# A change to a kernel

A Trainium2 kernel in Tile. Each change is traced through the code before it is run; then its result is given, and at the end why.

## The inputs

From the reference program:

~~~python
D_MODEL = 1024
BATCH = 1
SEQ = 1024
DEPTH = 1
HEAD_DIM = 64
BLOCK = 128
A_Q_HEADS = 16
A_KV_HEADS = 2
A_GROUP = A_Q_HEADS // A_KV_HEADS
A_WINDOW = 128
B_PATTERNS = ((128, 1), (512, 4), (2048, 16))
B_HEADS_PER_GROUP = 8
B_HEADS = B_HEADS_PER_GROUP * len(B_PATTERNS)
A_Q_W = A_Q_HEADS * HEAD_DIM
A_KV_W = A_KV_HEADS * HEAD_DIM
B_W = B_HEADS * HEAD_DIM
B_OUT_W = B_HEADS_PER_GROUP * HEAD_DIM
IN_W = A_Q_W + 2 * A_KV_W + 3 * B_W + 2 * D_MODEL
D_FF = -(-8 * D_MODEL // (3 * 256)) * 256
ROPE_THETA = 10000.0
LN_EPS = 1e-5
DEEPNORM_ALPHA = (2 * DEPTH) ** 0.25
DEEPNORM_BETA = (8 * DEPTH) ** -0.25
NEG_INF = -1e30
kernel_name = "hybrid_swa_sink_dilated_gated_deepnorm_adaln"
_drawn_inputs = setup_inputs
def setup_inputs(seed: int = 0) -> dict:
    key = jax.random.key(seed)
    ks = jax.random.split(key, 20)
    f32 = jnp.float32
    nrm = lambda k, shape, scale: jax.random.normal(k, shape, f32) * scale
    x = jax.random.normal(ks[0], (BATCH, SEQ, D_MODEL), f32)
    c = jax.random.normal(ks[1], (BATCH, D_MODEL), f32)
    offset = jax.random.randint(ks[2], (BATCH, 1), 0, 1024, dtype=jnp.int32)
    positions = offset + jnp.arange(SEQ, dtype=jnp.int32)[None, :]
    return {
        "x": x,
        "c": c,
        "positions": positions,
        "w_ada": nrm(ks[3], (DEPTH, D_MODEL, 6 * D_MODEL), 0.1 * D_MODEL ** -0.5),
        "b_ada": nrm(ks[4], (DEPTH, 6 * D_MODEL), 0.01),
        "w_in": nrm(ks[5], (DEPTH, D_MODEL, IN_W), D_MODEL ** -0.5),
        "sinks": nrm(ks[6], (DEPTH, A_Q_HEADS), 1.0),
        "w_branch_a": nrm(ks[7], (DEPTH, A_Q_W, D_MODEL), A_Q_W ** -0.5),
        "w_branch_b": nrm(ks[8], (DEPTH, B_OUT_W, D_MODEL), B_OUT_W ** -0.5),
        "w_o": nrm(ks[9], (DEPTH, D_MODEL, D_MODEL), DEEPNORM_BETA * D_MODEL ** -0.5),
        "ln1_g": 1.0 + nrm(ks[10], (DEPTH, D_MODEL), 0.02),
        "ln1_b": nrm(ks[11], (DEPTH, D_MODEL), 0.02),
        "w_gate_up": nrm(ks[12], (DEPTH, D_MODEL, 2 * D_FF), D_MODEL ** -0.5),
        "w_down": nrm(ks[13], (DEPTH, D_FF, D_MODEL), DEEPNORM_BETA * D_FF ** -0.5),
        "ln2_g": 1.0 + nrm(ks[14], (DEPTH, D_MODEL), 0.02),
        "ln2_b": nrm(ks[15], (DEPTH, D_MODEL), 0.02),
    }
def setup_inputs(seed=0):
    import zlib
    import numpy as np
    out = dict(_drawn_inputs(seed))
    spreads = {}
    factors = {'b_ada': 7.675,
     'sinks': 8.0,
     'ln1_g': 2.804,
     'ln1_b': 2.72,
     'ln2_g': 2.873,
     'ln2_b': 2.865}
    for name, (base, spread) in spreads.items():
        noise = np.random.default_rng([zlib.crc32(name.encode()), seed]).standard_normal(out[name].shape)
        drawn = base * np.exp(spread * noise) if base else spread * noise
        out[name] = __import__('jax').numpy.asarray(drawn.astype(out[name].dtype))
    for name, factor in factors.items():
        out[name] = (out[name] * factor).astype(out[name].dtype)
    return out
~~~

## The kernel

This version passes the check below. Parts that the changes do not touch are left out, as marked.

~~~python
import math
from contextlib import ExitStack
import numpy as np
import concourse.bass as bass
import concourse.tile as tile
from concourse import mybir
from concourse._compat import with_exitstack
F32 = mybir.dt.float32
F32R = mybir.dt.float32r
I32 = mybir.dt.int32
AF = mybir.ActivationFunctionType
OP = mybir.AluOpType
PSUM = bass.MemoryType.PSUM
DRAM = bass.MemoryType.DRAM
P = 128
T = 1024
D = 1024
KC = D // P
HD = 64
NB = T // P
TH = T // 2
A_PAIRS = 8
B_PAIRS = 4
B_DIL = (1, 4, 16)
D_FF = 2816
NF = D_FF // P
# ... lines 27 to 34 left out
class Weights:
# ... lines 36 to 39 left out
    def add(self, src, kh, scale=None, dest=None):
        self.jobs.append((src, kh, scale, dest))
    def send(self):
        while self.sent < min(len(self.jobs) if self.limit is None else self.limit, len(self.done) + self.ahead):
            raw = self.pool.tile([P, 512], F32, name="w_raw", tag="w_raw", bufs=self.ahead)
            self.nc.sync.dma_start(raw, self.jobs[self.sent][0])
            self.raws[self.sent] = raw
# ... lines 47 to 49 left out
        if scale is not None and i not in self.scaled:
            self.nc.gpsimd.tensor_tensor(self.raws[i], self.raws[i], scale(), op=OP.mult)
            self.scaled.add(i)
    def step(self):
# ... lines 54 to 58 left out
        _, kh, _, dest = self.jobs[i]
        raw = self.raws.pop(i)
        if dest is None:
            hi, lo = [self.pool.tile([P, 512], F32R, name=s, tag=s, bufs=4) for s in ("w_hi", "w_lo")]
        else:
            hi, lo = dest()
        self.nc.scalar.activation(hi, raw, AF.Copy)
        self.nc.vector.tensor_tensor(lo, raw, hi, op=OP.subtract)
        self.done.append((hi, lo, kh))
        self.send()
    def prepare(self, pieces):
        while len(self.done) < min(self.used + pieces, len(self.jobs)):
# ... lines 71 to 78 left out
H0, H1 = slice(0, 512), slice(512, 1024)
PRODUCTS = ("b11", "b21", "t2", "t1", "t3", "b22", "t4")
class Pairs:
    def __init__(self, nc, pool, wpool, source):
        self.nc, self.pool, self.wpool, self.source = nc, pool, wpool, source
        self.raws, self.sums, self.first, self.ready = {}, {}, {}, []
# ... lines 85 to 88 left out
    def first_load(self, p):
        self.first[p] = []
        for h in (H0, H1):
            raw = self.wpool.tile([P, TH], F32, name="w_raw", tag="w_raw", bufs=3)
            self.nc.sync.dma_start(raw, self.source(p, 0)[:, h])
            self.first[p].append(raw)
    def add(self, p, step, own=None):
        r1, r2 = self.raws[p]
        tt = self.nc.gpsimd.tensor_tensor
        if step == 0:
            self.sums[p] = own or [self.pool.tile([P, TH], F32, name=n, bufs=1) for n in ("s1", "s2")]
            tt(self.sums[p][0], r2[:, H0], r2[:, H1], op=OP.add)
        elif step == 1:
            tt(self.sums[p][1], self.sums[p][0], r1[:, H0], op=OP.subtract)
        elif step == 2:
            tt(r2[:, H0], r1[:, H0], r2[:, H0], op=OP.subtract)
        else:
            tt(r1[:, H1], r1[:, H1], self.sums[p][1], op=OP.subtract)
    def weights(self, p, i):
        if self.first.get(p):
            return self.first[p].pop(0)
        r1, r2 = self.raws[p]
        return (lambda: r1[:, H0], lambda: r1[:, H1], lambda: self.sums[p][1], lambda: self.sums[p][0],
                lambda: r2[:, H0], lambda: r1[:, H1], lambda: r2[:, H1])[i]()
    def split(self, p, i):
        hi, lo = [self.wpool.tile([P, 512], F32R, name=s, tag=s, bufs=4) for s in ("w_hi", "w_lo")]
        src = self.weights(p, i)
        self.nc.scalar.activation(hi, src, AF.Copy)
        self.nc.vector.tensor_tensor(lo, src, hi, op=OP.subtract)
        self.ready.append((hi, lo))
@with_exitstack
def decoder_layer(ctx: ExitStack, tc: tile.TileContext, I, out, dbg=None):
# ... lines 121 to 123 left out
    wpool = ctx.enter_context(tc.tile_pool(name="wpool", bufs=2))
    bigu = ctx.enter_context(tc.tile_pool(name="bigu", bufs=8))
    dram = ctx.enter_context(tc.tile_pool(name="dram", bufs=1, space=DRAM))
    ctx.enter_context(tc.manual_schedule())
    c_raw = const.tile([P, KC], F32, name="c_raw")
    nc.sync.dma_start(c_raw, I["c"])
    b_pp = const.tile([P, 48], F32, name="b_pp")
    ident = const.tile([P, P], F32, name="ident")
    nc.scalar.dma_start(ident, I["k_ident"])
    ones_r = const.tile([P, P], F32R, name="ones")
    ones = ones_r.bitcast(F32)
    def split(hi, lo, src):
        nc.scalar.activation(hi, src, AF.Copy)
        nc.vector.tensor_tensor(lo, src, hi, op=OP.subtract)
# ... lines 138 to 142 left out
    def wide(name, pool, parts=((0, 0), (0, 1), (1, 0), (1, 1))):
        ts = {(s, t, k): pool.tile([P, 4, TH], F32R, name=f"{name}{s}{t}{k}", tag="big")
              for t, k in parts for s in range(2)}
        return (lambda s, t, k: ts[s, t, k // 4][:, k % 4]), ts
    u, u_t = wide("u", bigu, ((1, 0), (0, 0), (0, 1), (1, 1)))
# ... lines 148 to 150 left out
    def mac(ps, w, m, first, last):
        nc.tensor.matmul(ps, w[0], m[0], start=first, stop=False)
        nc.tensor.matmul(ps, w[0], m[1], start=False, stop=False)
        nc.tensor.matmul(ps, w[1], m[0], start=False, stop=last)
    ws = Weights(nc, wpool)
# ... lines 156 to 161 left out
    for e in (46 + lead_gate_dc, *range(EARLY, 46)):
        add_chunk(I["w_in"][e], 2, 4)
    for dc in tail_gates:
        add_chunk(I["w_in"][46 + dc], 2, 4)
    steps = [(b, dc) for b in range(3) for dc in range(KC)]
    branch_w = [I["w_branch_a"][0], I["w_branch_a"][1], I["w_branch_b"]]
    gate_pairs = ((0, 1), (2, 7), (8, 9), (10, 11), (12, 13), (14, 15))
    EARLY_PAIRS = 4
    for x, _ in gate_pairs[:EARLY_PAIRS]:
        add_chunk(I["w_in"][46 + x], 2, 4)
# ... lines 172 to 174 left out
    late, pools = {}, {"bigu": bigu}
    def pair_dest(store, key, pool, name):
        def dest():
            if key not in store:
                store[key] = [pools[pool(key)].tile([P, 2, D], F32R, name=name, tag="big"), 0]
            hl, c = store[key]
            store[key][1] += 1
            return hl[:, 0, c * 512:(c + 1) * 512], hl[:, 1, c * 512:(c + 1) * 512]
        return dest
    for eh in range(2):
        for kp in range(4):
            add_chunk(I["w_o"][eh, kp], 2, 1, lambda eh=eh: gates[2][:, eh * 512:(eh + 1) * 512],
                      pair_dest(late, kp, lambda kp: "low", "o_hl") if eh else None)
# ... lines 188 to 208 left out
    h_d = dram.tile([NF, P, T], F32, name="h_d")
    hs_d = dram.tile([NF // 2, 4, P, TH], F32, name="hs_d")
    wt2_d = dram.tile([NF // 2, 4, P, TH], F32, name="wt2_d")
# ... lines 212 to 214 left out
    with tc.tile_pool(name="pro", bufs=2) as pro:
# ... lines 216 to 219 left out
        def fetch(j):
            wa_t[j] = pro.tile([P, 2, D], F32, name="wa", bufs=4)
            xt_t[j] = pro.tile([P, T], F32, name="xt", bufs=4)
            if j == KC - 1:
                nc.sync.dma_start(xt_t[j], I["xT"][j])
            for s in range(2):
                nc.sync.dma_start(wa_t[j][:, s], I["w_ada_m"][j][:, s * D:(s + 1) * D])
            if j < KC - 1:
                nc.sync.dma_start(xt_t[j], I["xT"][j])
        HEAD = slice(0, 2 * P), slice(2 * P, T)
        def fetch_early(e, *parts):
            if e not in raw_t:
                raw_t[e] = pro.tile([P, T], F32, name="e_raw", bufs=NE)
            for c in [HEAD[x] for x in parts] or [slice(0, T)]:
                nc.sync.dma_start(raw_t[e][:, c], I["w_in"][early_src[e]][:, c])
        nc.sync.dma_start(b_pp, I["b_ada_pp"])
# ... lines 236 to 246 left out
        nc.sync.dma_start(freq, I["k_freq"])
        nc.sync.dma_start(sin_t.bitcast(I32), I["positions"].to_broadcast([P, T]))
# ... lines 249 to 254 left out
        pc = [ps_t.tile([P, TH], F32, name="pt") for _ in range(2)]
# ... lines 256 to 264 left out
        def ada_sum(j, ss=(0, 1)):
            if j == 0:
                nc.vector.tensor_scalar(b_pp[:, 8:16], b_pp[:, 8:16], 1.0, None, op0=OP.add)
                raw = pro.tile([P, 2], F32, name="mod_raw", bufs=1)
            mod_t[j] = mods[j]
            for h in range(2 if j == 0 else 1):
                c = slice(h * TH, (h + 1) * TH) if j == 0 else slice(0, D)
                for s in ss:
                    nc.vector.tensor_tensor_reduce(
                        out=wa_t[j][:, s, c], in0=wa_t[j][:, s, c], in1=c_all[:, c], scale=1.0,
                        scalar=raw[:, s:s + 1] if h else b_pp[:, 8 * s + j:8 * s + j + 1], op0=OP.mult, op1=OP.add,
                        accum_out=(raw if j == 0 and h == 0 else mod_t[j])[:, s:s + 1])
# ... lines 277 to 292 left out
        def first_macs(j):
# ... lines 294 to 301 left out
            def low(e, k):
                mms(e, k, 0, 1)
            steps = [(high, x) for x in todo] + [(low, x) for x in todo]
# ... lines 305 to 309 left out
            hh, lh, hl = (0, 0), (1, 0), (0, 1)
            if j == 0:
                for e, t, x in ([(e, 0, hh) for e in range(3)] + [(0, 0, lh), (0, 0, hl), (3, 0, hh)]
                                + [(e, 0, x) for x in (lh, hl) for e in (1, 2)] + [(e, 1, hh) for e in range(NE)]
                                + [(e, 1, lh) for e in range(3)] + [(3, 0, lh), (3, 0, hl), (3, 1, lh)]
                                + [(e, 1, hl) for e in range(NE)]):
                    one(e, t, *x)
                return
            if j == 2:
                for es, x in ((range(NE), hh), (range(2), lh), (range(NE), hl), (range(2, NE), lh)):
# ... lines 320 to 343 left out
        def early_high(j, part=None):
            if j not in early_w:
# ... lines 346 to 349 left out
                early[j] = [pool.tile([P, TH], F32, name=("pj", "s", "po", "pt")[j]) for _ in range(2)]
            c = slice(0, T) if part is None else HEAD[part]
            nc.scalar.activation(low_t["e", j][0][:, c], raw_t[j][:, c], AF.Copy)
        def early_low(j, part=None):
            c = slice(0, T) if part is None else HEAD[part]
            hi, lo = low_t["e", j]
            nc.vector.tensor_tensor(lo[:, c], raw_t[j][:, c], hi[:, c], op=OP.subtract)
# ... lines 357 to 371 left out
        for j in range(KC):
            if j + 4 < KC:
                fetch(j + 4)
            if j == 3:
                for n, t_ in (("k_mask", mask), ("k_mask_c", mask_c)):
                    nc.sync.dma_start(t_, I[n])
                nc.sync.dma_start(sinks, I["sinks"].to_broadcast([P, 16]))
# ... lines 379 to 391 left out
            if j in (4, 5):
                next(tables)
            if j == KC - 2:
                next(tables)
            if 0 < j < KC - 1:
                ada_sum(j + 1)
            if j == KC - 1:
                next(tables)
# ... lines 400 to 408 left out
        for _ in tables:
# ... lines 410 to 414 left out
    def soon(n, fn):
        later.append([n, fn])
# ... lines 417 to 422 left out
    def flush():
        while later:
            tick()
    def gemm_u(ps, w, steps=(1, 5)):
# ... lines 427 to 435 left out
    def project(e, evacuate):
        if e in early:
            ps = early.pop(e)
# ... lines 439 to 442 left out
        ps = [ps_pj.tile([P, TH], F32, name="pj") for _ in range(2)]
# ... lines 444 to 467 left out
    def q_stacks(e, r, box):
        def stack(res, h):
# ... lines 470 to 473 left out
            box.setdefault("q", []).append(q)
# ... lines 475 to 478 left out
    def k_stacks(e, r, box):
        def stack(res, h):
# ... lines 481 to 487 left out
            box.setdefault("kh", []).append(kh)
            box.setdefault("kl", []).append(kl)
# ... lines 490 to 507 left out
    def scores(un, qr):
# ... lines 509 to 512 left out
        pss = [ps_s.tile([P, 2, 2, P], F32, name="s") for _ in range(2)]
        blocks = [(i, 2 * qr + i, 0 if prev(2 * qr + i) else 1) for i in range(2)]
        for i, b, lo in blocks:
            for h in range(2):
                for n, ks in enumerate((khs, kls)):
                    nc.tensor.matmul(pss[h][:, i, lo:], box["q"][h][:, b * P:(b + 1) * P],
                                     ks[h][:, (b - 1 + lo) * P:(b + 1) * P], start=i == 0 and n == 0,
                                     stop=i == 1 and n == 1, skip_group_check=True)
        for h in range(2):
            for i, b, lo in blocks:
                nc.vector.tensor_tensor_reduce(
                    out=probs[:, h, i, lo:], in0=pss[h][:, i, lo:], in1=un["mask"][:, lo:], scale=-QS,
# ... lines 525 to 533 left out
    def slots_of(un, b0, b1):
        slots = []
        for b in range(b0, b1):
            if un["prev"](b):
                slots.append((b, b - 1))
            slots.append((b, b))
        return slots
    def turn_probs(un, qr):
        probs, half = un.pop(("probs", qr)), qr // 2
# ... lines 543 to 557 left out
    def weigh(un, half):
        slots = slots_of(un, 4 * half, 4 * half + 4)
        jobs, i = [], 0
        while i < len(slots):
            b, kb = slots[i]
            n = 2 if i + 1 < len(slots) and slots[i + 1][1] == kb else 1
            jobs.append((kb, i, n, (b - 4 * half) * P))
            i += n
        po = ps_o.tile([P, TH], F32, name="po")
        pts = un.pop(("pts", half))
# ... lines 568 to 596 left out
    def send_sums(p):
        es = sums.pop(("es", p))
# ... lines 599 to 603 left out
    def fetch_bcast(key, src):
        last = key in [(B_PAIRS - 1, g) for g in range(3)]
        wb = att.tile([P, T], F32, name="vt" if last else "wb", bufs=1)
# ... lines 607 to 609 left out
    def scale_a(p):
        o = outs.pop(p)
        nc.vector.tensor_tensor(o, o, sums.pop(p), op=OP.mult)
# ... lines 613 to 633 left out
    def combine_weights(p):
        buf = sums.pop(p)
# ... lines 636 to 646 left out
    def combine_apply(p, g):
        og, o0, r = outs[p, g], outs[p, 0], B_DIL[g]
        nc.vector.tensor_tensor(og, og, sums.pop((p, g)), op=OP.mult)
# ... lines 650 to 659 left out
    for p in range(B_PAIRS):
        for g in range(3):
            units.append({"b": (p, g), "box": {}, "prev": see_prev[g], "mask": masks[g]})
    for p in range(A_PAIRS):
        units.append({"a": p, "kv": p // 4, "box": {}, "prev": see_prev[0], "mask": mask_a,
# ... lines 665 to 667 left out
        nc.scalar.activation(dst, ps, AF.Tanh, scale=0.5)
        nc.vector.tensor_scalar(dst, dst, 0.5, 0.5, op0=OP.mult, op1=OP.add)
    def act_sigmoid(dst, ps):
        nc.scalar.activation(dst, ps, AF.Tanh, scale=0.5)
        nc.scalar.activation(dst, dst, AF.Copy, bias=0.5, scale=0.5)
    def stream():
# ... lines 674 to 689 left out
        for dc in tail_gates:
            last = dc == tail_gates[-1]
            g = att.tile([P, T], F32, name="vt" if last else "r", bufs=1)
            sigmoid = act_sigmoid if last else sigmoid_half
            yield from project(46 + dc, lambda t, ps: sigmoid(g[:, t * TH:(t + 1) * TH], ps))
            (nc.gpsimd if last else nc.sync).dma_start(ga_d[dc], g)
# ... lines 696 to 699 left out
    def pump(upto):
        while progress[0] < min(upto, total):
            next(flow)
# ... lines 703 to 706 left out
    def tasks(n, i):
        last = unit(n - 1)
        if "b" in last and i == 0:
            send_stats(last)
            if last["b"][1] == 2:
                combine_load(last["b"][0])
        parts = (combine_shares, combine_weights, lambda p: fetch_bcast((p, 0), wt_d[p, 0]))
        if "b" in last and last["b"][1] == 2 and i > (last["b"][0] == B_PAIRS - 1):
            parts[i - 1 - (last["b"][0] == B_PAIRS - 1)](last["b"][0])
        if "a" in last and i == 2:
            send_sums(last["a"])
        if "a" in last and i == 3 and last["a"] < A_PAIRS - 1:
            fetch_bcast(last["a"], wa_d[last["a"]])
        last = unit(n - 2)
        if last.get("b", (0, 0))[1] == 2:
            p = last["b"][0]
# ... lines 723 to 726 left out
        if "a" in last and i == 1 and last["a"] < A_PAIRS - 1:
            scale_a(last["a"])
# ... lines 729 to 733 left out
    def input_sums(k, c, i):
        cols = slice(c * 256, (c + 1) * 256)
        if i == 0:
            sums["x", c] = buf = att.tile([P, T], F32, name=("cst", "wb")[c], bufs=1)
            for h in range(2):
                nc.sync.dma_start(buf[:, h * TH:(h + 1) * TH].rearrange("p (t c) -> p t c", t=2),
                                  I["xT"][k + 4 * h].rearrange("p (t c) -> p t c", t=2)[:, :, cols])
# ... lines 741 to 756 left out
    gate_banks = early.pop(NE - 1)
    pump(1)
    g_early = att.tile([P, T], F32, name="cst", bufs=1)
    for t, ps in enumerate(gate_banks):
# ... lines 761 to 768 left out
        at = lambda x: pump(min(int(start + (stop - start) * (i + x) / 4), total - 1))
# ... lines 770 to 793 left out
    for _ in flow:
# ... lines 795 to 803 left out
    pools["low"] = low = ctx.enter_context(tc.tile_pool(name="low", bufs=6, reuse_waits="tile"))
    ph2b = ExitStack()
    mix = ph2b.enter_context(tc.tile_pool(name="mix", bufs=2, reuse_waits="tile"))
# ... lines 807 to 810 left out
    def send_parts(upto):
        while o_sent[0] < min(upto, len(o_src)) and len(o_raws) < 2:
            raw = mix.tile([P, T], F32, name="o_raw", bufs=2)
            nc.sync.dma_start(raw, o_src[o_sent[0]])
            o_raws.append(raw)
            o_sent[0] += 1
    last_wb = []
    def o_part(pool):
        raw = o_raws.pop(0)
        p = o_made[0]
        if p == A_PAIRS - 1:
            nc.vector.tensor_tensor(raw, raw, last_wb.pop(), op=OP.mult)
        hl = pool.tile([P, 2, T], F32R, name="o_hl", tag="big")
        split(hl[:, 0], hl[:, 1], raw)
        o_made[0] += 1
        send_parts(len(o_src))
        return hl
    def fetch_last():
# ... lines 829 to 831 left out
        last_wb.append(wb)
    shsc = misc.tile([P, 2, KC], F32, name="shsc")
    def ada_steps():
        for m in (2, 3, 4):
            acc = mix.tile([P, T], F32, name="acc", bufs=1)
            raws = {}
            for k in range(KC + 1):
                if k < KC:
                    raws[k] = mix.tile([P, T], F32, name="a_raw", bufs=2)
                    nc.sync.dma_start(raws[k], I["w_ada"][k * P:(k + 1) * P, m * D:(m + 1) * D])
# ... lines 842 to 847 left out
            if m == 2:
                gt = mix.tile([P, T], F32, name="gate2", bufs=1)
                nc.sync.dma_start(gt, I["b_ada"][:, m * D:(m + 1) * D].to_broadcast([P, D]))
                hl = [mix.tile([P, T], F32R, name="a_hl", tag="a_raw", bufs=2) for _ in range(2)]
                split(*hl, acc)
                yield
                yield
                for t in range(2):
                    s = slice(t * TH, (t + 1) * TH)
                    ps = ps_2.tile([P, TH], F32, name="p2")
                    for x in range(2):
                        nc.tensor.matmul(ps, ones_r, hl[x][:, s], start=x == 0, stop=x == 1)
# ... lines 860 to 871 left out
    B = {}
    def operand(name, pool):
        B[name] = [pool.tile([P, 4, TH], F32R, name=f"{name}{s}", tag="big") for s in ("h", "l")]
    def split_to(name, k, src, eng=None):
        hi, lo = B[name]
        nc.scalar.activation(hi[:, k], src, AF.Copy)
        (eng or nc.vector).tensor_tensor(lo[:, k], src, hi[:, k], op=OP.subtract)
    def product(pieces, ps, i, first, between=None):
        hi, lo = pieces.ready.pop(0)
        b = B[PRODUCTS[i]]
        for k in range(4):
# ... lines 883 to 885 left out
            for n, (w, m) in enumerate(((hi, b[0]), (hi, b[1]), (lo, b[0]))):
                nc.tensor.matmul(ps, w[:, c], m[:, k], start=first and k == 0 and n == 0, stop=k == 3 and n == 2,
                                 skip_group_check=True)
    gw = Pairs(nc, gp, wpool, lambda p, s: I["w_in"][46 + gate_pairs[p][s]])
    for name, t, k in (("b11", 0, 0), ("b21", 0, 1), ("b22", 1, 1)):
        B[name] = [u_t[s, t, k] for s in range(2)]
    for name in ("t2", "t1", "t3"):
        operand(name, low)
    operand("t4", bigu)
# ... lines 895 to 897 left out
    def load_sums(pool, tag, n):
        for _ in range(n):
            name, k = t_todo.pop(0)
            raw = pool.tile([P, 2, TH], F32, name="xs", tag=tag, bufs=2)
            nc.sync.dma_start(raw, t_d[T_AT[name], k:k + 2].rearrange("k p c -> p k c"))
            t_raw.append((name, slice(k, k + 2), raw))
    def next_sums(n):
        for _ in range(n):
            if t_raw:
                split_to(*t_raw.pop(0))
    def piece():
        ws.step()
        gw.ready.append(ws.done[ws.used][:2])
        ws.used += 1
    load_sums(mix, "o_raw", 2)
    load_sums(mix, "a_raw", 2)
    acc, gated = {}, {}
    done, stored = [], []
    def after():
# ... lines 917 to 919 left out
        for tile, x, t, tanh in done:
# ... lines 921 to 923 left out
            stored.append(lambda tile=tile, x=x, t=t: nc.sync.dma_start(ga_d[x][:, t * TH:(t + 1) * TH], tile))
        done.clear()
    def early_gate(p):
        gated[p] = mix.tile([P, TH], F32, name="gy", tag="half", bufs=4)
        nc.scalar.activation(gated[p], acc[p][0], AF.Copy)
        nc.vector.tensor_tensor(gated[p], gated[p], acc[p].pop(1), op=OP.add)
        done.append((gated[p], gate_pairs[p][0], 0, True))
    jobs = [(p, i) for p in range(len(gate_pairs)) for i in range(2 if p < EARLY_PAIRS else 0, 7)]
    prepared = [0]
    def prepare(upto):
        while prepared[0] < min(upto, len(jobs)):
# ... lines 935 to 937 left out
            gw.split(p, i)
            prepared[0] += 1
    for _ in range(ws.used, len(ws.done)):
        gw.ready.append(ws.done[ws.used][:2])
        ws.used += 1
    for n in range(2 * EARLY_PAIRS):
        p, i = divmod(n, 2)
        acc.setdefault(p, []).append(ps_2.tile([P, TH], F32, name="p2"))
        product(gw, acc[p][i], i, True)
        while len(gw.ready) < min(3, 2 * EARLY_PAIRS - 1 - n):
# ... lines 948 to 963 left out
    def gate_pair(p, i, x, ps, g):
        first, second = gate_pairs[p]
# ... lines 966 to 968 left out
        elif i == 1:
            nc.vector.tensor_tensor(g["c11"], g["c11"], x, op=OP.add)
            done.append((g["c11"], first, 0, True))
        elif i == 2:
            g["gt"] = mix.tile([P, T], F32, name="gt", bufs=2)
            nc.scalar.activation(g["gt"][:, H0], x, AF.Copy)
        elif i == 3:
            g["sx"] = gp.tile([P, T], F32, name="sx", bufs=1)
            nc.scalar.activation(g["sx"][:, H0], x, AF.Copy)
        elif i == 4:
            nc.scalar.activation(g["sx"][:, H1], x, AF.Copy)
            nc.gpsimd.tensor_tensor(g["sx"][:, H1], g["sx"][:, H1], g["sx"][:, H0], op=OP.add)
        elif i == 5:
            nc.vector.tensor_tensor(g["gt"][:, H0], g["gt"][:, H0], x, op=OP.add)
            done.append((g["sx"][:, H1], second, 1, True))
            done.append((g["gt"][:, H0], first, 1, True))
        else:
            nc.scalar.activation(g["gt"][:, H1], x, AF.Tanh, scale=0.5)
            done.append((g["gt"][:, H1], second, 0, False))
    parts = []
    n = 0
    for p in range(len(gate_pairs)):
        ps = dict(zip("ab", acc[p])) if p in acc else {}
        g, last = {}, p == len(gate_pairs) - 1
        for i in range(7):
# ... lines 994 to 1005 left out
            if i in (2, 3, 4) and not last:
# ... lines 1007 to 1009 left out
            if last:
# ... lines 1011 to 1014 left out
                if 2 <= i < 6:
                    parts.append(o_part(bigu))
                if i >= 4:
                    ws.step()
            elif p and i in (1, 2, 4, 6) or (p == 1 and i == 3):
                next(ada, None)
# ... lines 1021 to 1024 left out
    merged = [zp.tile([P, 4, T], F32, name="zt", tag="zt") for _ in range(2)]
# ... lines 1026 to 1042 left out
    def split_merged(dcs):
        for dc in dcs:
            for t in range(2):
                split(mg(0, t, dc), mg(1, t, dc), mrg(dc, t))
# ... lines 1047 to 1049 left out
    for i, (b, dc) in enumerate(steps):
# ... lines 1051 to 1053 left out
        ps = [ps_2.tile([P, TH], F32, name="p2") for _ in range(2)]
# ... lines 1055 to 1065 left out
        if (b == 0 and 2 <= dc < 6) or (b == 1 and dc in (3, 5)):
            following.append(o_part(low))
        if b == 1 and dc == KC - 1:
            following += [o_part(low) for _ in range(2)]
# ... lines 1070 to 1073 left out
        next(ada, None)
        fetch_gate(i + 1)
        if i == 2 * KC + 1:
            mg, _ = wide("m", bigu)
# ... lines 1078 to 1080 left out
    for _ in ada:
        pass
    B.clear()
    def norm_params(n):
        gb = misc.tile([P, 2, D], F32, name="gb", tag="gb")
        for i, s in enumerate("gb"):
            nc.sync.dma_start(gb[:, i], I[f"ln{n}_{s}"].to_broadcast([P, D]))
# ... lines 1088 to 1093 left out
    def moments(tb):
        mv = misc.tile([P, 2], F32, name="bmv", bufs=3)
        nc.vector.bn_aggr(mv, bst.pop(tb))
# ... lines 1097 to 1109 left out
    def norm_shared(tb, gb, dst):
        z = zrow(tb)
        mv, rs = moments(tb)
        yield
        nc.vector.reciprocal(rs[:, 0:1], rs[:, 0:1])
        nc.vector.scalar_tensor_tensor(rs[:, 1:2], mv[:, 0:1], -1.0, rs[:, 0:1], op0=OP.mult, op1=OP.mult)
        nc.scalar.activation(z, z, AF.Identity, bias=rs[:, 1:2], scale=rs[:, 0:1])
        yield
        nc.vector.tensor_tensor(z, z, gb[:, 0], op=OP.mult)
        nc.vector.tensor_tensor(z, z, gb[:, 1], op=OP.add)
        nc.sync.dma_start(dst[tb * P:(tb + 1) * P], z)
    zt = [zp.tile([P, 4, T], F32, name="zt", tag="zt") for _ in range(2)]
# ... lines 1122 to 1127 left out
    def fetch_x(tb, eh, pool):
        xr_t[tb, eh] = pool.tile([P, 512], F32, name="xr", tag="half" if eh == 0 else "r", bufs=XB[eh])
        nc.sync.dma_start(xr_t[tb, eh], I["x"][tb * P:(tb + 1) * P, eh * 512:(eh + 1) * 512])
    def fetch_pair(tb, tag):
        pair = mix.tile([P, T], F32, name="xr2", tag=tag, bufs=2)
        for i in range(2):
            xr_t[tb + i, 0] = pair[:, i * 512:(i + 1) * 512]
            nc.sync.dma_start(xr_t[tb + i, 0], I["x"][(tb + i) * P:(tb + i + 1) * P, :512])
    def residual(ps, tb, eh):
        nc.vector.scalar_tensor_tensor(zrow(tb)[:, eh * 512:(eh + 1) * 512], xr_t.pop((tb, eh)), ALPHA, ps,
                                       op0=OP.mult, op1=OP.add)
    banks = [ps_2.tile([P, TH], F32, name="p2") for _ in range(NB)]
# ... lines 1140 to 1153 left out
    w_late = [ws.take(2) for _ in range(4)]
    ps2x.close()
    ph2b.close()
    gx = ctx.enter_context(tc.tile_pool(name="gx", bufs=2, side="right", reuse_waits="tile"))
# ... lines 1158 to 1162 left out
    nc.sync.dma_start(lnpp.rearrange("p a b -> p (a b)"), I["ln1_pp"])
# ... lines 1164 to 1182 left out
    raw11 = low.tile([P, 4, TH], F32, name="raw11", tag="big")
    raw21 = x2p.tile([P, 4, TH], F32, name="raw21")
    def early_input(dc):
        name, raw, k = ("b11", raw11, dc) if dc < 4 else ("b21", raw21, dc - 4)
        if name not in B:
            operand(name, bigu)
        turned(raw[:, k], 0, dc)
        split_to(name, k, raw[:, k], nc.gpsimd)
    gu = Pairs(nc, gx, wpool, lambda p, s: I["w_gate_up"][s * NF + p])
# ... lines 1192 to 1196 left out
    for tb in range(NB):
        half_stats(tb, 0)
        ps = ps_f.tile([P, TH], F32, name="pf")
        for k in range(KC):
            mac(ps, m_blk(k, tb), w_late[k // 2](k % 2), k == 0, k == KC - 1)
            if k in INPUT_AT.get(tb, ()):
                early_input(next(input_dc))
# ... lines 1204 to 1208 left out
        if tb in (1, 2):
            gu.load(tb - 1)
            for step in range(3):
                gu.add(tb - 1, step, [spare[:, 1], gx.tile([P, TH], F32, name="s3", bufs=1)] if tb == 2 and step == 0 else None)
        if tb in (3, 4):
            gu.split(tb - 3, 0)
            gu.split(tb - 3, 1)
# ... lines 1216 to 1219 left out
    for name, pool in (("t2", bigu), ("t1", bigu), ("t3", low), ("b22", low)):
        operand(name, pool)
    raw_t2 = low.tile([P, 4, TH], F32, name="raw_t2", tag="big")
# ... lines 1223 to 1231 left out
    def late_rest(name, ks=range(4)):
        if name not in B:
            operand(name, low)
# ... lines 1235 to 1237 left out
    def early_gate(p):
        gated[p] = spare[:, 0] if p == 1 else wpool.tile([P, TH], F32, name="w_raw", tag="w_raw", bufs=3)
        nc.scalar.activation(gated[p], acc[p][0], AF.Copy)
        nc.vector.tensor_tensor(gated[p], gated[p], acc[p].pop(1), op=OP.add)
    opening = [(p, i) for p in range(EARLY_PAIRS) for i in range(2)] + [(0, 2), (0, 3), (0, 4)]
    for n, (p, i) in enumerate(opening[:-3]):
        acc.setdefault(p, []).append(ps_f.tile([P, TH], F32, name="pf"))
# ... lines 1245 to 1248 left out
        if n:
            gu.split(*opening[n + 3])
# ... lines 1251 to 1261 left out
    jobs = [(p, i) for p in range(NF) for i in range(2 if p < EARLY_PAIRS else 0, 7)]
    prepared = [3]
    def g_prepare(upto):
        while prepared[0] < min(upto, len(jobs)):
# ... lines 1266 to 1268 left out
            gu.split(p, i)
            prepared[0] += 1
    def last_ada():
        acc5 = misc.tile([P, T], F32, name="gate5", bufs=1)
        for k in range(KC):
            raw = ev.tile([P, T], F32, name="a_raw", bufs=1)
            nc.scalar.dma_start(raw, I["w_ada"][k * P:(k + 1) * P, 5 * D:])
            yield
            yield
            yield
            if k == 0:
                nc.vector.tensor_scalar(acc5, raw, c_act[:, 0:1], None, op0=OP.mult)
            else:
                nc.vector.scalar_tensor_tensor(acc5, raw, c_act[:, k:k + 1], acc5, op0=OP.mult, op1=OP.add)
            yield
        hl = [ev.tile([P, T], F32R, name=n, tag=n, bufs=1) for n in ("a_raw", "a_lo")]
        split(*hl, acc5)
        yield
        nc.sync.dma_start(acc5, I["b_ada"][:, 5 * D:].to_broadcast([P, D]))
        yield
        for t in range(2):
            s = slice(t * TH, (t + 1) * TH)
            ps = ps_x.tile([P, TH], F32, name="px")
            for x in range(2):
                nc.tensor.matmul(ps, ones_r, hl[x][:, s], start=x == 0, stop=x == 1)
            nc.vector.tensor_tensor(acc5[:, s], ps, acc5[:, s], op=OP.add)
        nc.vector.tensor_scalar(acc5, acc5, 1.0, None, op0=OP.add)
        gates[5] = acc5
    ada = last_ada()
    NP = NF // 2
    ORDER = (0, 1, 2, 3, 5, 4, 6)
    sets = [(kind, j) for kind in "wh" for j in range(NP)]
    def sum_set(kind, j, x, y):
        queue = nc.gpsimd if (kind, j) == ("h", NP - 1) else nc.scalar
        for i, halves in enumerate((x, y)):
            f = 2 * j + i
            src = I["w_down"][f * P:(f + 1) * P, :] if kind == "w" else h_d[f]
            for t in range(2):
                queue.dma_start(halves[t], src[:, t * TH:(t + 1) * TH])
        for _ in range(5):
            yield
        (x0, x1), (y0, y1) = x, y
        tt = nc.vector.tensor_tensor
        while not granted():
            yield
        if kind == "w":
            tt(x0, x1, x0, op=OP.subtract)
            tt(x1, y1, x1, op=OP.subtract)
            yield
            while not granted():
                yield
            tt(y1, y1, x0, op=OP.subtract)
            tt(y0, y0, y1, op=OP.subtract)
        else:
            tt(y1, x1, y1, op=OP.add)
            tt(x1, x0, x1, op=OP.subtract)
            yield
            while not granted():
                yield
            tt(x0, y1, x0, op=OP.subtract)
            tt(y0, y0, x0, op=OP.subtract)
        yield
        yield
        for i, tile in enumerate((x0, x1, y0, y1)):
            nc.sync.dma_start((wt2_d if kind == "w" else hs_d)[j, i], tile)
        for _ in range(5):
            yield
    lanes, slot = [None] * 3, [False]
    def granted():
        free, slot[0] = slot[0], False
        return free
    def lane_tiles(lane):
        if lane == 0:
            tiles = [wpool.tile([P, TH], F32, name="w_raw", tag="w_raw", bufs=3) for _ in range(3)]
            tiles.append(gx.tile([P, TH], F32, name="s3", bufs=1))
            return tiles[:2], tiles[2:]
        if lane == 1:
            tiles = [ev.tile([P, T], F32, name=n, tag=n, bufs=1) for n in ("a_raw", "a_lo")]
        else:
            gb = misc.tile([P, 2, D], F32, name="gb", tag="gb")
            tiles = [gb[:, 0], gb[:, 1]]
        return [[x[:, H0], x[:, H1]] for x in tiles]
    def sums_ahead(p, i):
        slot[0] = p == NF or i in (0, 5, 6)
        for lane, first in enumerate(((4, 0), (8, 0), (4, 3))):
            if lanes[lane] and next(lanes[lane], "end") == "end":
                lanes[lane] = None
            if (not lanes[lane] and (p, i) > first and p < (20, NF + 1, 19)[lane] and sets
# ... lines 1357 to 1399 stand in the diff
        ps = dict(zip("ab", acc.pop(p))) if p in acc else {}
        if p == 1:
            x2_ctx.close()
            ev = ctx.enter_context(tc.tile_pool(name="ev", bufs=1, side="right", reuse_waits="tile"))
        s, g = {}, [None, None]
        def kept(name):
            if p:
                return ev.tile([P, TH], F32, name=name, bufs=4 if name == "g" else 1)
            return x2p.tile([P, TH], F32, name="r", tag="r", bufs=6)
        for i in range(7):
            if (p, i) in jobs:
                g_prepare(n + 3)
            if (p, i) == (0, 5):
                early_gate(3)
            bank = "abacaca"[i]
            if bank not in ps and (p, i) in jobs:
                ps[bank] = ps_f.tile([P, TH], F32, name="pf")
            if (p, i) in jobs:
                product(gu, ps[bank], i, i in (0, 1, 3))
                n += 1
            x = ps.get(bank)
            if i in (0, 2):
                g[i // 2] = gated.get(p) if i == 0 else None
                if not g[i // 2]:
                    g[i // 2] = kept("g")
                    nc.scalar.activation(g[i // 2], x, AF.Copy)
            if (p, i) == (0, 2):
                g_prepare(4)
                late_rest("t4")
            if i in (3, 4):
                s[i] = kept(f"c{i}")
                nc.scalar.activation(s[i], x, AF.Copy)
            if i in (1, 5):
                t = i // 5
                if t or p not in gated:
                    nc.vector.tensor_tensor(g[t], g[t], x, op=OP.add)
                if t or p:
                    nc.scalar.activation(g[t], g[t], AF.Silu)
            if i == 4:
                nc.gpsimd.tensor_tensor(s[4], s[4], s[3], op=OP.add)
            if i == 6:
                nc.vector.tensor_tensor(g[0], g[0], x, op=OP.mult)
                nc.vector.tensor_tensor(g[1], g[1], s[4], op=OP.mult)
                for t in range(2):
                    nc.sync.dma_start(h_d[p][:, t * TH:(t + 1) * TH], g[t])
            if (p, i) == (0, 4):
                nc.scalar.activation(g[0], g[0], AF.Silu)
            if p + 1 < NF:
                if i == 5 and p + 2 < NF:
                    gu.load(p + 2)
                if i in (2, 3, 4) and p:
                    gu.add(p + 1, i - 2)
            else:
                if i == 0:
                    dn_load(2)
                if i >= 3:
                    dn_prepare(2 * i - 4, 4)
            sums_ahead(p, i)
# ... lines 1458 to 1466 stand in the diff
        tmp = ev.tile([P, TH], F32, name="g", bufs=4)
        nc.vector.tensor_tensor(tmp, ps, gates[5][:, es], op=OP.mult)
        nc.vector.scalar_tensor_tensor(z, z, ALPHA if first else 1.0, tmp, op0=OP.mult, op1=OP.add)
# ... lines 1470 to 1476 stand in the diff
        bst[tb] = st8[:, tb * 12:(tb + 1) * 12].rearrange("p (a b) -> p a b", a=2)
    bank_a = [ps_f.tile([P, TH], F32, name="pf") for _ in range(4)]
    bank, norms = None, []
    def norm_steps():
        norms[:] = [x for x in norms if next(x, "end") != "end"]
    for n, i in enumerate(ORDER[:-1]):
        if i in (1, 3):
            bank = [(ps_f, ps_x)[t // 2].tile([P, TH], F32, name=("pf", "px")[t // 2]) for t in range(4)]
        ps = bank if i % 2 else bank_a
        tb0, eh, first = {0: (0, 0, True), 1: (0, 0, False), 2: (0, 1, True), 3: (4, 1, True), 4: (4, 1, False),
                          5: (0, 1, False)}[i]
# ... lines 1488 to 1494 stand in the diff
            norm_steps()
            if (n, j) in GAINS:
                gain(*GAINS[n, j], gb1)
            if (n, j) == (4, 9):
                gb2 = norm_params(2)
            if i == 4 and j in (2, 4, 6):
                norms.append(norm_shared(j // 2 - 1, gb2, out))
                norm_steps()
        for t in range(4):
            for j in range(shared, NP):
                dn_mac(ps[t], n * NP + j, t, i in (0, 1, 3) and j == 0, j == NP - 1)
            dn_add(tb0 + t, eh, ps[t], first)
# ... lines 1507 to 1527 stand in the diff
def _layout(a):
    x = a["x"][0]
    w_in = a["w_in"][0]
    half = np.arange(HD // 2)
    perm = np.concatenate([half[:16], half[:16] + 32, half[16:], half[16:] + 32])
    def rot(w):
        return w.reshape(D, -1, HD)[:, :, perm].reshape(D, -1)
    qa, ka, va, qb, kb, vb, ga, gb = np.split(w_in, np.cumsum([1024, 128, 128, 1536, 1536, 1536, 1024]), axis=1)
    cols = []
    for p in range(B_PAIRS):
        for g in range(3):
            c = slice(g * 512 + p * P, g * 512 + (p + 1) * P)
            cols += [rot(kb[:, c]), vb[:, c], rot(qb[:, c])]
    cols += [rot(qa[:, :P]), va, rot(ka), rot(qa[:, P:]), ga, gb]
    wa = a["w_ada"][0]
    wb = a["w_branch_a"][0]
    i = np.arange(P)[:, None]
    j = np.arange(P)[None, :]
    cur, strict, incl = i >= j, j > i, j >= i
    bias = lambda m: np.where(m, 0.0, NEG).astype(np.float32)
    lane = np.arange(P) % HD
    fi = 16 * (lane // 32) + lane % 16
    freq = np.stack([(10000.0 ** (-fi / 32.0)), np.where(lane % 32 < 16, -1.0, 1.0),
                     np.full(P, np.pi / 2)], 1).astype(np.float32)
    f = np.ascontiguousarray
    return {
        "x": x,
        "xT": f(x.T.reshape(KC, P, T)),
        "c": f(a["c"][0].reshape(KC, P).T),
        "positions": a["positions"],
        "w_ada_m": f(wa[:, :2 * D].reshape(D, 2, KC, P).transpose(2, 3, 1, 0).reshape(KC, P, 2 * D)),
        "w_ada": wa,
        "b_ada": a["b_ada"],
        "b_ada_pp": f(a["b_ada"][0].reshape(48, P).T),
        "w_in": _chunks(np.concatenate(cols, axis=1), KC),
        "sinks": a["sinks"],
        "w_branch_a": f(np.stack([_chunks(wb[:512], 4), _chunks(wb[512:], 4)])),
        "w_branch_b": _chunks(a["w_branch_b"][0], 4),
        "w_o": f(a["w_o"][0].reshape(4, 2, P, 2, 512).transpose(3, 0, 2, 1, 4).reshape(2, 4, P, 1024)),
        "ln1_g": a["ln1_g"], "ln1_b": a["ln1_b"],
        "ln1_pp": f(np.concatenate([a["ln1_g"][0].reshape(KC, P).T, a["ln1_b"][0].reshape(KC, P).T], axis=1)),
        "w_gate_up": _chunks(a["w_gate_up"][0], KC),
        "w_down": a["w_down"][0],
        "ln2_g": a["ln2_g"], "ln2_b": a["ln2_b"],
        "k_ident": np.eye(P, dtype=np.float32),
        "k_mask": f(np.stack([bias(strict), bias(incl), bias(cur)], 1)),
        "k_mask_c": bias(cur & (i // 64 == j // 64)),
        "k_freq": f(freq),
    }
def kernel(**inputs):
    import concourse.bacc as bacc
    from concourse.bass_utils import run_bass_kernel_spmd
    arrays = _layout({k: np.asarray(v) for k, v in inputs.items()})
    nc = bacc.Bacc("TRN2", target_bir_lowering=False, num_devices=1, dynamic_dma_scratch_size=2048)
    feed, aps = {}, {}
    for name, a in arrays.items():
        a = np.ascontiguousarray(a)
        feed[f"in_{name}"] = a
        aps[name] = nc.dram_tensor(f"in_{name}", a.shape, mybir.dt.from_np(a.dtype), kind="ExternalInput").ap()
    out = nc.dram_tensor("out", (T, D), F32, kind="ExternalOutput").ap()
    with tile.TileContext(nc) as tc:
        decoder_layer(tc, aps, out)
    r = run_bass_kernel_spmd(nc, [feed], core_ids=[0])
    return r.results[0]["out"].reshape(1, T, D)
~~~

## The check

Each version is built for the chip and then run in the instruction-level simulator with its race detector on. The run must end, and the outputs must be finite and agree with the reference within bounds. A version can fail by a data race, a semaphore race, a deadlock, NaN or inf, wrong values, a read of memory that it has not written, or a refusal by the build. The simulator fills memory that was never written with NaN and refuses most reads of bytes that still belong to an earlier tile. Tile gives a tile its slot at its first write; tiles of one tag take their slots in the order in which the code first writes them, while other ready work may be reordered; a deadlock over slots is found when the kernel is built. The race detector takes semaphore waits and drains, with what follows from them, as order. Queue order serves between TensorE's matmuls and transposes, except in the row-tile case below; on another engine it does not order a compute instruction's write after an earlier compute instruction's read, whatever the distance. It also counts as data races, when nothing orders them, two engines on one PSUM bank and 32-partition quadrant, reads included; two matmuls from different row tiles of one tiling mode into one bank and quadrant; and two Pool instructions in which different Q7 cores both read or both write the same 16 partitions, the cores being counted from each operand's start partition. A wait on an engine's compute instruction covers its earlier compute instructions. Most reads of SBUF or PSUM bytes last written under another tensor's name are refused, padding included.

## Change 1, to the kernel above

~~~diff
--- before.py
+++ after.py
@@ -1357,43 +1357,44 @@
                     and (sets[0][0] == "w" or 2 * sets[0][1] + 1 < p - (p < NF and i < 3))):
                 lanes[lane] = sum_set(*sets.pop(0), *lane_tiles(lane))
                 next(lanes[lane])
-    dn_raw, dn_op = {}, {}
+    dn_raw, dn_op, loaded = {}, {}, [0]
     DN = 7 * NP
+    raw_places = ["r2", "r1"] * 2
+    def raw_place(u):
+        if u == 12:
+            raw_places[:0] = ["w_hi", "w_lo"] * 2
+        if u == 28:
+            raw_places[:0] = ["a_raw", "a_lo"]
+        place = raw_places.pop(0)
+        raw_places.append(place)
+        if place[0] == "w":
+            return [wpool.tile([P, 512], F32, name="dnw", tag=place, bufs=4) for _ in range(2)]
+        pool, bufs = (gx, 2) if place[0] == "r" else (ev, 1)
+        raw = pool.tile([P, 2, TH], F32, name="dn", tag=place, bufs=bufs)
+        return [raw[:, 0], raw[:, 1], raw]
     def dn_load(upto):
-        while len(dn_raw) < min(upto, DN):
-            u = len(dn_raw)
+        while loaded[0] < min(upto, DN):
+            u = loaded[0]
+            loaded[0] += 1
             i, j = ORDER[u // NP], u % NP
-            raw = gx.tile([P, 2, TH], F32, name="dn", tag="r1" if u % 2 else "r2", bufs=2)
-            dn_raw[u] = raw
+            raw = dn_raw[u] = raw_place(u)
             f = 2 * j + (i in (1, 5, 6))
             rows = slice(f * P, (f + 1) * P)
-            nc.sync.dma_start(raw[:, 0], {0: h_d[f][:, H0], 1: h_d[f][:, H0], 2: hs_d[j, 0], 3: hs_d[j, 3], 4: hs_d[j, 1],
+            nc.sync.dma_start(raw[0], {0: h_d[f][:, H0], 1: h_d[f][:, H0], 2: hs_d[j, 0], 3: hs_d[j, 3], 4: hs_d[j, 1],
                                           5: hs_d[j, 2], 6: h_d[f][:, H1]}[i])
-            nc.sync.dma_start(raw[:, 1], {0: I["w_down"][rows, H0], 1: I["w_down"][rows, H0], 2: wt2_d[j, 3], 3: wt2_d[j, 0],
+            nc.sync.dma_start(raw[1], {0: I["w_down"][rows, H0], 1: I["w_down"][rows, H0], 2: wt2_d[j, 3], 3: wt2_d[j, 0],
                                           4: wt2_d[j, 1], 5: I["w_down"][rows, H1], 6: wt2_d[j, 2]}[i])
-    places = ["bigu"] * 8 + ["low"] * 6 + ["w"] * 2
-    def dn_place(u):
-        if u == 33:
-            places.insert(0, "a")
-        place = places.pop(0)
-        places.append(place)
-        if place == "w":
-            hi, lo = [[wpool.tile([P, 512], F32R, name=s, tag=s, bufs=4) for _ in range(2)] for s in ("w_hi", "w_lo")]
-            for i in range(2):
-                split(hi[i], lo[i], dn_raw[u][:, i])
-            return hi, lo
-        if place == "a":
-            hl = [ev.tile([P, 2, TH], F32R, name=n, tag=n, bufs=1) for n in ("a_raw", "a_lo")]
-        else:
-            op = pools[place].tile([P, 2, 2, TH], F32R, name="dn", tag="big")
-            hl = [op[:, x] for x in range(2)]
-        split(*hl, dn_raw[u])
-        return [[x[:, i] for i in range(2)] for x in hl]
     def dn_prepare(upto, ahead):
         while len(dn_op) < min(upto, DN):
             u = len(dn_op)
             dn_load(u + 1)
-            dn_op[u] = dn_place(u)
+            op = dn_op[u] = pools["bigu" if u % 14 < 8 else "low"].tile([P, 2, 2, TH], F32R, name="dn", tag="big")
+            raw = dn_raw.pop(u)
+            if len(raw) == 3:
+                split(op[:, 0], op[:, 1], raw[2])
+            else:
+                for i in range(2):
+                    split(op[:, 0, i], op[:, 1, i], raw[i])
             dn_load(u + 1 + ahead)
     n = 0
     for p in range(NF):
@@ -1458,9 +1459,7 @@
             if p > 1:
                 next(ada, None)
     gb1 = norm_params(1)
-    GAINS = {(0, 3): (0, 0), (0, 5): (1, 0), (0, 7): (2, 0), (0, 9): (3, 0), (1, 5): (0, 1), (1, 7): (1, 1),
-             (2, 3): (2, 1), (2, 5): (3, 1), (2, 7): (4, 1), (2, 9): (5, 1), (3, 3): (6, 1), (3, 5): (7, 1),
-             (4, 2): (4, 0), (4, 4): (5, 0), (4, 6): (6, 0), (4, 8): (7, 0)}
+    GAINS = {(n, (2 if n == 3 else 3) + t * (1 if n == 3 else 2)): (t + n // 2 * 4, (n + 1) // 2 % 2) for n in range(4) for t in range(4)}
     def dn_add(tb, eh, ps, first):
         es = slice(eh * 512, (eh + 1) * 512)
         z = zrow(tb)[:, es]
@@ -1470,7 +1469,7 @@
     def dn_mac(ps, u, t, first, last):
         op, c = dn_op[u], slice(t * P, (t + 1) * P)
         for n, (x, y) in enumerate(((0, 0), (0, 1), (1, 0))):
-            nc.tensor.matmul(ps, op[x][0][:, c], op[y][1], start=first and n == 0, stop=last and n == 2,
+            nc.tensor.matmul(ps, op[:, x, 0, c], op[:, y, 1], start=first and n == 0, stop=last and n == 2,
                              skip_group_check=True)
     st8 = gx.tile([P, TH], F32, name="s3", bufs=1)
     for tb in range(NB):
@@ -1488,7 +1487,7 @@
         shared = NP - 3 if i in (3, 4) else NP
         for j in range(shared):
             u = n * NP + j
-            dn_prepare(u + (12 if u < 3 else 14 if u < 22 else 15), 4)
+            dn_prepare(u + 13, 9)
             for t in range(4):
                 dn_mac(ps[t], u, t, i in (0, 1, 3) and j == 0, j == NP - 1)
             sums_ahead(NF, 1)
@@ -1507,21 +1506,25 @@
             if not first:
                 half_stats(tb0 + t, eh)
             if shared < NP:
-                dn_prepare(n * NP + shared + 15 + t, 4)
+                dn_prepare(n * NP + 21 + min(t, 1), 9)
                 norm_steps()
-    norms.append(norm_shared(3, gb2, out))
+                if (i, t) == (4, 0):
+                    norms.append(norm_shared(3, gb2, out))
     for t in range(4):
         for j in range(NP):
             dn_mac(bank_a[t], 6 * NP + j, t, False, j == NP - 1)
-        for _ in range(3):
+        if t in (0, 3):
             norm_steps()
         dn_add(4 + t, 0, bank_a[t], True)
         half_stats(4 + t, 0)
         if t == 3:
             norm_quick(7, gb2, out)
         else:
-            norms.append(norm_shared(4 + t, gb2, out))
+            x = norm_shared(4 + t, gb2, out)
+            next(x)
+            next(x)
             norm_steps()
+            norms.append(x)
 def _chunks(w, kc):
     n = w.shape[1] // P
     return np.ascontiguousarray(w.reshape(kc, P, n, P).transpose(2, 1, 0, 3).reshape(n, P, kc * P))
~~~

### Trace

1. Hunks in order.
 - Loader: `raw_place` picks raw buffers from gx `r2`/`r1`, wpool `w_hi`/`w_lo` (from index 12) and ev `a_raw`/`a_lo` (from index 28). `dn_place` is removed, and operands live only in bigu (8) and low (6) under tag `big`.
 - `GAINS` becomes a comprehension.
 - `dn_mac` indexes one [P,2,2,TH] tile.
 - The main loop calls `dn_prepare(u + 13, 9)`, and the `shared < NP` loop uses `n * NP + 21 + min(t, 1)`.
 - `norm_shared(3)` starts at (4,0), and the last four norms are stepped by hand.

2. `GAINS`, by hand.
 - n=0: keys j=3,5,7,9 give (0..3, 0).
 - n=1: the same j give (0..3, 1).
 - n=2: (4..7, 1).
 - n=3: j=2..5 give (4..7, 0), and `shared` is 8 there, so all four keys are reached.
 - First `dn_add` uses: n=0 needs (0..3,0), n=2 needs (0..3,1), n=3 needs (4..7,1), and the final loop needs (4..7,0). Each gain comes earlier in the code, once, for all 16 pairs. The new table is sound.

3. Operand shape. `op[:, x, 0, c]` is 128 columns of F32R for the stationary side, and `op[:, y, 1]` is 512 columns for the moving side. Output is one bank. `split(op[:, 0], op[:, 1], raw[2])` covers [P,2,TH] on both sides, and the two-tile branch splits halves of 512. These are legal.

4. Operand slots. `u % 14 < 8` gives bigu 8 and low 6. At iteration u the last operand made is u+12, which reuses the slot of u-2, whose matmuls are already in the code. In n=3 (i=3), after j=7, u=40, operands reach 52. The t loop asks for 54 at t=0 and 55 after, so operand 53 reuses 39 and 54 reuses 40. Operands 41..43 are still needed and untouched. For n=5 the last shared u is 62, upto 75 then 76 and 77. Operand 75 reuses 61, 76 reuses 62, neither pending. No cycle here.

5. Raw slots, first trips. At (21,3..6) `dn_prepare(2 * i - 4, 4)` makes operands 0..7 and loads up to index 11. At u=0, operand 8 calls `dn_load(18)`: indices 12..15 take `w_hi`,`w_lo`,`w_hi`,`w_lo` (two tiles each, four bufs per tag), 16 takes `r2`, 17 takes `r1`. Index 17 reuses the slot of index 9, which is split only in the next trip. Does that close a cycle? The load waits on nc.sync, while split 9 runs on ScalarE and VectorE from data already requested earlier on sync. Nothing in split 9 needs load 17, so this is a stall only. The last `w_hi`/`w_lo` users, the `gu.split` tiles, are all consumed before this loop.

6. When is index 28, the first `a_raw`, loaded? `dn_load(op + 1 + 9)` reaches index 28 at op=19, and op=19 is made when `u + 13 >= 20`, so at u=7 (n=0, j=7). Previously tag `a_raw` was taken by operand 33 at u=20 (`u + 14 >= 34`). So it moves 13 iterations earlier, and lane 1 of the sums uses the same bufs=1 tags. Who holds them at u=7?

7. Lane 1 timing. For `("h", 9)` the condition `2 * 9 + 1 < p - (p < NF and i < 3)` needs (20,3) or later, and lanes 0 and 2 stop at p<20 and p<19, so only lane 1 can take it.
 - Start at (20,3) at the earliest. Five yields carry it to (21,1). `granted()` opens only at i in (0,5,6), so first ops are at (21,5), second at (21,6).
 - The u=0 call is the second trailing yield, and the stores come in the u=1 call.
 - Five yields (u=1..5) follow, and the generator ends at u=6.
 - A start at (20,6) gives the same grants.
 - In the same u=6 call `("h", 10)` starts (21 < 22), and `lane_tiles(1)` makes new `a_raw` and `a_lo` tiles, filled at once by `queue = nc.gpsimd`.

8. `("h", 10)` started at u=6 with slot open each call: yields through u=10, first ops at u=11, second ops at u=12, the second trailing yield at u=13, and `nc.sync.dma_start(... hs_d)[j, i], tile)` in the u=14 call. This agrees with the old code: it loaded `hs_d[10, 0]` (index 32) at u=15 and took `a_raw` at u=20, both just after u=14.

9. Following step 6 with that. At u=7 `dn_load` makes a `dn` tile with tag `a_raw`, bufs=1, and writes it with `nc.sync.dma_start(raw[0], ...)`. The slot belongs to the h10 tile, which is still to be read by the ops at u=11 and u=12 and by the sync stores at u=14. So the sync queue's load waits for a release that depends on stores placed behind it on that same sync queue. `tc.manual_schedule()` is in force, so the code order holds on that queue. That is a cycle. Even if h10 had started in the u=0 call, the earliest its condition allows, its stores would fall in the u=8 call, still behind the load at u=7. Index 29 repeats it with `a_lo`.

10. A second fault on the same hunk. The new lookahead loads index u+21 at iteration u, so index 32, `hs_d[10, 0]`, is read at u=11, three calls before its stores at u=14. That read would take DRAM nobody has written. It would only be met in a run, after a build that succeeded.

11. Norm steps, briefly. norm 0 runs at j=2,3,4, norm 1 at 4,5,6, norm 2 at 6,7 and t=0. norm 3 is appended after t=0 and ends at t=3. In the final loop x4 is ended at t=1, x5 at t=2, and x6 by the `norm_steps()` opening t=3. Every `z` row is stored once. `bmv` has three bufs and its readers come two steps in, so nothing extra is held. `norm_quick` is left out.

12. Weighing. Gains, operand slots and norm stepping hold. The loader takes `a_raw` at u=7 while lane 1 still owes sync stores from that slot. This slot cycle is found when the kernel is built, ahead of the unwritten `hs_d[10, 0]` read, which ranks second. The forecast is a deadlock over slots.

Verdict before the run: it deadlocks (chance of passing: 4 in 100).

### Result

The version deadlocked.

~~~text
DeadlockException: Deadlock detected!
Tile dn_14263 (needed by I-14264, InstDMACopy from kernel.py::1383) is waiting for a slot of tag 'a_raw' of pool 'ev' (bufs=1); all of that tag's slots are held by a_raw_14254.
If the tiles on a line above must be live at the same time, raise bufs= for their tag or give some of them another tag.
  line 1591, in kernel: with tile.TileContext(nc) as tc:
~~~

## Why change 1 failed

Another version passed the same check. Against the failing version:

~~~diff
--- before.py
+++ after.py
@@ -1353,7 +1353,7 @@
         for lane, first in enumerate(((4, 0), (8, 0), (4, 3))):
             if lanes[lane] and next(lanes[lane], "end") == "end":
                 lanes[lane] = None
-            if (not lanes[lane] and (p, i) > first and p < (20, NF + 1, 19)[lane] and sets
+            if (not lanes[lane] and (p, i) > first and p < (21, NF + 1, 19)[lane] and sets
                     and (sets[0][0] == "w" or 2 * sets[0][1] + 1 < p - (p < NF and i < 3))):
                 lanes[lane] = sum_set(*sets.pop(0), *lane_tiles(lane))
                 next(lanes[lane])
@@ -1363,7 +1363,7 @@
     def raw_place(u):
         if u == 12:
             raw_places[:0] = ["w_hi", "w_lo"] * 2
-        if u == 28:
+        if u == 36:
             raw_places[:0] = ["a_raw", "a_lo"]
         place = raw_places.pop(0)
         raw_places.append(place)
@@ -1490,7 +1490,7 @@
             dn_prepare(u + 13, 9)
             for t in range(4):
                 dn_mac(ps[t], u, t, i in (0, 1, 3) and j == 0, j == NP - 1)
-            sums_ahead(NF, 1)
+            sums_ahead(NF, u)
             norm_steps()
             if (n, j) in GAINS:
                 gain(*GAINS[n, j], gb1)
~~~

The rule comes from the message: a `dn` tile needs the only slot of tag `a_raw` (bufs=1), which `a_raw_14254` holds. The code shows why that slot cannot come free.

`if u == 28:` puts `a_raw` next in `raw_places`. `dn_prepare(u + 13, 9)` makes operand 19 at u=7, and `dn_load` then reaches index 28. One call earlier, at u=6, lane 1 finished ("h", 9) and started ("h", 10) in fresh `a_raw` and `a_lo` tiles. Its add and three subtractions come at u=11 and u=12, and its `nc.sync.dma_start` stores at u=14. The load is also on `nc.sync`, ahead of those stores, under `tc.manual_schedule()`, so each waits for the other.

The ids fit: `a_raw`, `a_lo`, four loads, the operand tile and two split instructions fill 14254 to 14262. Then come `dn_14263` and I-14264.

`if u == 36:` moves the first such load to operand 27, at u=15, which removes the cycle. `p < (21, NF + 1, 19)[lane]` lets lane 0 take ("h", 9), likely leaving lane 1 free at u=0, so the stores fall at u=8. Alone it would not help, since u=8 is still after u=7. Together they cure the order. The passing kernel took `a_raw` only at u=20, for operand 33.

On a chip. The build stops while the instructions are being ordered, so no program exists and nothing reaches a chip.

The trace in hindsight. The forecast was right, by the real cause. Step 9 decided it, on the counts of steps 6 to 8: load at u=7, ("h", 10) started at u=6, stores at u=14. Two side remarks are wrong, and the forecast rests on neither. Step 1 says that the last four norms are stepped by hand, but the code does so only for 4, 5 and 6, since `t == 3` calls `norm_quick`. Step 8 calls u=20 "just after" u=14, but it is six calls later. The id gap settles the open start range in step 7: both starts considered there lead to u=6, as the message shows.

Step 10's second fault holds by count: index 32 is loaded at u=11 and `hs_d[10, 0]` is stored at u=14 (not run). The passing version does not have it if ("h", 10) starts at u=0, with stores at u=8; that start is likely, not printed. Step 9 leans on `tc.manual_schedule()` keeping code order, which the result supports. Step 11 leaves `norm_quick` unseen.

To carry over. When a deeper load lookahead borrows a bufs=1 tag from a background generator, count the call in which the generator's last store is issued. Check that the borrowing load, especially on the same queue, and every load of the stored data come after it.
